# A change to a kernel

A Trainium2 kernel in Tile. Each change is traced through the code before it is run; then its result is given, and at the end why.

## The inputs

From the reference program:

~~~python
D_MODEL = 1024
BATCH = 1
SEQ = 512
DEPTH = 2
N_MIXERS = 2
N_GLA_LAYERS = (DEPTH + 1) // 2
N_ATTN_LAYERS = DEPTH // 2
GRID_W = 64
GLA_HEADS = 4
GLA_KEY_DIM = D_MODEL // 2
GLA_VAL_DIM = D_MODEL
GLA_DK = GLA_KEY_DIM // GLA_HEADS
GLA_DV = GLA_VAL_DIM // GLA_HEADS
GLA_GATE_RANK = 16
GLA_GATE_NORMALIZER = 16.0
GLA_CHUNK = 64
GLA_IN_DIM = 2 * GLA_KEY_DIM + 2 * GLA_VAL_DIM + 2 * GLA_GATE_RANK
ATTN_HEAD_DIM = 128
ATTN_Q_HEADS = D_MODEL // ATTN_HEAD_DIM
ATTN_KV_HEADS = 2
ATTN_GROUP = ATTN_Q_HEADS // ATTN_KV_HEADS
ATTN_QKV_DIM = (ATTN_Q_HEADS + 2 * ATTN_KV_HEADS) * ATTN_HEAD_DIM
QUERY_BLOCK = 128
ROPE_THETA = 10000.0
ROPE_PAIRS_PER_AXIS = ATTN_HEAD_DIM // 4
D_FF = 2816
CONV_WIDTH = 3
NORM_EPS = 1e-6
kernel_name = 'hybrid_gla_gqa2drope_convffn_encoder'
_drawn_inputs = setup_inputs
def setup_inputs(seed: int = 0) -> dict:
    key = jax.random.key(seed)
    ks = jax.random.split(key, 20)
    nrm = lambda k, shape, s: jax.random.normal(k, shape, jnp.float32) * s
    NG, NA = N_GLA_LAYERS, N_ATTN_LAYERS
    return {
        'x': nrm(ks[0], (BATCH, SEQ, D_MODEL), 1.0),
        'norm_mix': 1.0 + nrm(ks[1], (DEPTH, D_MODEL), 0.01),
        'norm_ffn': 1.0 + nrm(ks[2], (DEPTH, D_MODEL), 0.01),
        'gla_w_in': nrm(ks[3], (NG, D_MODEL, GLA_IN_DIM), D_MODEL ** -0.5),
        'gla_w_gate_up_f': nrm(ks[4], (NG, GLA_GATE_RANK, GLA_KEY_DIM), GLA_GATE_RANK ** -0.5),
        'gla_b_gate_f': nrm(ks[5], (NG, GLA_KEY_DIM), 0.1),
        'gla_w_gate_up_b': nrm(ks[6], (NG, GLA_GATE_RANK, GLA_KEY_DIM), GLA_GATE_RANK ** -0.5),
        'gla_b_gate_b': nrm(ks[7], (NG, GLA_KEY_DIM), 0.1),
        'gla_norm': 1.0 + nrm(ks[8], (NG, GLA_DV), 0.01),
        'gla_w_out': nrm(ks[9], (NG, GLA_VAL_DIM, D_MODEL), GLA_VAL_DIM ** -0.5),
        'attn_w_qkv': nrm(ks[10], (NA, D_MODEL, ATTN_QKV_DIM), D_MODEL ** -0.5),
        'attn_q_norm': 1.0 + nrm(ks[11], (NA, ATTN_HEAD_DIM), 0.01),
        'attn_k_norm': 1.0 + nrm(ks[12], (NA, ATTN_HEAD_DIM), 0.01),
        'attn_w_out': nrm(ks[13], (NA, ATTN_Q_HEADS * ATTN_HEAD_DIM, D_MODEL),
                          (ATTN_Q_HEADS * ATTN_HEAD_DIM) ** -0.5),
        'ffn_w_up': nrm(ks[14], (DEPTH, D_MODEL, 2 * D_FF), D_MODEL ** -0.5),
        'ffn_w_conv': nrm(ks[15], (DEPTH, CONV_WIDTH, 2 * D_FF), CONV_WIDTH ** -0.5),
        'ffn_b_conv': nrm(ks[16], (DEPTH, 2 * D_FF), 0.01),
        'ffn_w_down': nrm(ks[17], (DEPTH, D_FF, D_MODEL), D_FF ** -0.5),
    }
def setup_inputs(seed=0):
    import zlib
    import numpy as np
    out = dict(_drawn_inputs(seed))
    spreads = {}
    factors = {'norm_mix': 4.313,
     'norm_ffn': 5.795,
     'gla_b_gate_f': 2.853,
     'gla_b_gate_b': 2.903,
     'gla_norm': 8.0,
     'attn_q_norm': 38.552,
     'attn_k_norm': 45.035,
     'ffn_b_conv': 16.48}
    for name, (base, spread) in spreads.items():
        noise = np.random.default_rng([zlib.crc32(name.encode()), seed]).standard_normal(out[name].shape)
        drawn = base * np.exp(spread * noise) if base else spread * noise
        out[name] = __import__('jax').numpy.asarray(drawn.astype(out[name].dtype))
    for name, factor in factors.items():
        out[name] = (out[name] * factor).astype(out[name].dtype)
    return out
~~~

## The kernel

This version passes the check below.

~~~python
from contextlib import ExitStack
import concourse.bass as bass
from concourse import mybir
from concourse._compat import with_exitstack
from concourse.masks import make_identity, make_lower_triangular
F32 = mybir.dt.float32
F32R = mybir.dt.float32r
U8 = mybir.dt.uint8
AF = mybir.ActivationFunctionType
ALU = mybir.AluOpType
P = 128
S = 512
D = 1024
KC = D // P
NT = S // P
EPS = 1e-6
GH, DK, DV = 4, 128, 256
CHUNK = 64
QH, HD = 8, 128
DFF = 2816
FC = DFF // P
N_PARTS = 4
HS_LAG = 3
F_STEPS = 6
NORM_ON = 'dve'
QADD = 'dve'
LAGS = (3, 5)
GATES = ({1: 0, 2: 1, 4: 2, 5: 3, 7: 4}, {1: 5, 2: 6, 4: 7})
PC_NORM = 0
PC_BG = PC_NORM + 32
PC_QK = PC_BG + 8
PC_N = PC_QK + 4
@with_exitstack
def hybrid_encoder_kernel(
    ctx: ExitStack,
    tc,
    xT: bass.AP,
    par: bass.AP,
    conv: bass.AP,
    gla_norm: bass.AP,
    w_gate: bass.AP,
    rope: bass.AP,
    scan_mask: bass.AP,
    w_vg: bass.AP,
    w_r: bass.AP,
    w_kq: bass.AP,
    w_gout: bass.AP,
    w_akq: bass.AP,
    w_av: bass.AP,
    w_aout: bass.AP,
    w_up: bass.AP,
    w_down: bass.AP,
    out: bass.AP,
):
    nc = tc.nc
    pe, act, dve, pool, sync = nc.tensor, nc.scalar, nc.vector, nc.gpsimd, nc.sync
    mm = pe.matmul
    cp = ctx.enter_context(tc.tile_pool(name="cp", bufs=1))
    sp = ctx.enter_context(tc.tile_pool(name="sp", bufs=1))
    pp = ctx.enter_context(tc.tile_pool(name="pp", bufs=1, space=bass.MemoryType.PSUM))
    uid = [0]
    def nm(s):
        uid[0] += 1
        return f"{s}{uid[0]}"
    PS = {"acc": 2, "s": 3, "pt": 2, "po": 1}
    def bank(tag, n):
        return pp.tile([P, S], F32, tag=tag, bufs=PS[tag], name=nm(n))
    def pair(tag, bufs, dt, n):
        return sp.tile([P, 2 * S], dt, tag=tag, bufs=bufs, name=nm(n))
    def big(dt, n):
        return pair("g", 22, dt, n)
    def tmp(tag, n, w=S):
        return sp.tile([P, w], F32, tag=tag, bufs={"u": 4, "t": 6, "sq": 3}[tag], name=nm(n))
    def tiny(w, n, tag="tiny"):
        return sp.tile([P, 8], F32, tag=tag, bufs={"tiny": 36, "tiny2": 4}[tag], name=nm(n))[:, :w]
    x = [cp.tile([P, S], F32, name=f"x{c}") for c in range(KC)]
    prm = cp.tile([P, PC_N], F32, name="prm")
    class Weights:
        def __init__(self):
            self.todo, self.made, self.raw = [], {}, {}
        def add(self, src):
            for i in range(src.shape[0]):
                self.todo += [(src, i, 0), (src, i, 1)]
        def make(self, key):
            src, i, h = key
            if h == 0 and (id(src), i) not in self.raw:
                t = sp.tile([P, 4 * S], F32, tag="raw", bufs=2, name=nm("raw"))
                sync.dma_start(t, src[i])
                self.raw[id(src), i] = t
            r = self.raw[id(src), i][:, h * 2 * S : (h + 1) * 2 * S]
            hi, lo = pair("wh", 3, F32R, "wh"), pair("wl", 3, F32R, "wl")
            self.split(hi, lo, r, 2 if src is w_vg and i < 2 else 1)
            self.made[id(src), i, h] = (hi, lo)
        def split(self, hi, lo, r, pieces):
            n = 2 * S // pieces
            for q in range(pieces):
                sl = slice(q * n, (q + 1) * n)
                act.activation(hi[:, sl], r[:, sl], AF.Copy)
                dve.tensor_tensor(lo[:, sl], r[:, sl], hi[:, sl].bitcast(F32), ALU.subtract)
        def half(self, src, n):
            key = (id(src), n // 2, n % 2)
            while key not in self.made:
                self.make(self.todo.pop(0))
            if self.todo:
                self.make(self.todo.pop(0))
            return self.made.pop(key)
    W = Weights()
    up = [w_up[i] for i in range(2)]
    down = [w_down[i] for i in range(2)]
    for a in (w_vg, w_kq, w_gout, up[0], down[0]):
        W.add(a)
    qk_order = [w_akq[i : i + 1] for i in range(w_akq.shape[0])]
    for a in qk_order[:2] + [w_av] + qk_order[2:] + [w_aout, up[1], down[1]]:
        W.add(a)
    act.dma_start(prm, par)
    raw = [sp.tile([P, 4 * S], F32, tag="raw", bufs=2, name=f"first{i}") for i in range(2)]
    for c in range(KC):
        sync.dma_start(x[c], xT[c * P : (c + 1) * P, :])
        r = slice((c % 4) * S, (c % 4 + 1) * S)
        sync.dma_start(raw[c // 4][:, r], w_vg[c // 4, :, r])
        W.raw[id(w_vg), c // 4] = raw[c // 4]
    ident = cp.tile([P, P], F32, name="ident")
    make_identity(nc, ident)
    two = tmp("u", "two")
    dve.memset(two[:, :P], 2.0 ** -5)
    dve.memset(two[:, P : 2 * P], -(2.0 ** -6))
    warm = bank("po", "warm")
    for i in range(8):
        mm(warm[:, :P], two[:, :P], two[:, P : 2 * P], start=i == 0, stop=i == 7)
    halfneg = cp.tile([P, 8], F32, name="halfneg")
    dve.tensor_copy(halfneg, warm[:, :8])
    ones = cp.tile([P, 1], F32, name="ones")
    dve.memset(ones, 1.0 / D)
    bd = cp.tile([P, 2], F32, name="bd")
    dve.memset(bd, 0.0)
    dve.memset(bd[0:64, 0:1], 1.0 / HD)
    dve.memset(bd[64:128, 1:2], 1.0 / HD)
    def rsqrt_eps(src, w, n, scale=None, tag="tiny"):
        t = tiny(w, n, tag)
        if scale is None:
            dve.tensor_scalar(t, src, EPS, None, ALU.add)
        else:
            dve.tensor_scalar(t, src, scale, EPS, ALU.mult, ALU.add)
        r = tiny(w, n, tag)
        pool.tensor_tensor(r, t, halfneg[:, :w], ALU.pow)
        return r
    def bcast_rows(cols):
        ps = bank("po", "bc")
        for j in range(NT):
            mm(ps[:, j * P : (j + 1) * P], cols[j], ident, start=True, stop=True)
        return ps
    class Norm:
        def __init__(self, idx):
            self.idx = idx
            self.ss = None
            self.hl = [None] * KC
            self.done = 0
        def chunk(self, c, late=False):
            w = prm[:, PC_NORM + self.idx * KC + c : PC_NORM + self.idx * KC + c + 1]
            t = pair("xhl", 8, F32R, "xhl")
            act.activation(t[:, :S], x[c], AF.Copy, scale=w)
            dve.scalar_tensor_tensor(t[:, S:], x[c], w, t[:, :S].bitcast(F32), ALU.mult, ALU.subtract)
            self.hl[c] = (t[:, :S], t[:, S:])
            if not late:
                self.square(c)
        def square(self, c):
            q = tmp("sq", "sq")
            act.activation(q, x[c], AF.Square)
            if self.ss is None:
                self.ss = q
            else:
                pool.tensor_tensor(self.ss, self.ss, q, ALU.add)
            self.done += 1
        def tokens(self):
            assert self.done == KC
            ps = bank("po", "ms")
            for j in range(NT):
                mm(ps[:, j : j + 1], self.ss[:, j * P : (j + 1) * P], ones, start=True, stop=True)
            r = rsqrt_eps(ps[:, :NT], NT, "rtok")
            self.rtok = cp.tile([P, NT], F32, name=nm("rtok"))
            dve.tensor_copy(self.rtok, r)
        def rows(self):
            b = bcast_rows([self.rtok[:, j : j + 1].to_broadcast([P, P]) for j in range(NT)])
            self.R = sp.tile([P, S], F32, tag="R", bufs=1, name=nm("R"))
            dve.tensor_copy(self.R, b)
    def mm3(ps, wh, wl, mh, ml, start, stop):
        mm(ps, wh, mh, start=start, stop=False)
        mm(ps, wh, ml, start=False, stop=False)
        mm(ps, wl, mh, start=False, stop=stop)
    def feature_steps(wh, wl, hl, ps):
        for k in range(KC):
            sl = slice(k * P, (k + 1) * P)
            mm3(ps, wh[:, sl], wl[:, sl], *hl[k], k == 0, k == KC - 1)
            yield
    def feature_tile(*a):
        for _ in feature_steps(*a):
            pass
    def token_steps(src, i0, hl, ps, width, per_half):
        for hf in range(KC // per_half):
            wh, wl = W.half(src, i0 + hf)
            for kk in range(per_half):
                k = hf * per_half + kk
                sl = slice(kk * width, (kk + 1) * width)
                for j in range(NT):
                    js = slice(j * P, (j + 1) * P)
                    xh, xl = hl[k][0][:, js], hl[k][1][:, js]
                    st, sp_ = k == 0, k == KC - 1
                    mm(ps[j][:, :width], xh, wh[:, sl], start=st, stop=False)
                    mm(ps[j][:, :width], xh, wl[:, sl], start=False, stop=False)
                    mm(ps[j][:, :width], xl, wh[:, sl], start=False, stop=sp_)
                yield
    def token_tiles(*a):
        for _ in token_steps(*a):
            pass
    def out_steps(src, hl, nxt):
        pss, ws = {}, {}
        def part(ng, ks):
            if ng not in pss:
                pss[ng] = [bank("s" if ng % 2 else "acc", "op") for _ in range(2)]
            for k in ks:
                hf, kk = divmod(k, 4)
                if (ng, hf) not in ws:
                    ws[ng, hf] = W.half(src, ng * 2 + hf)
                wh, wl = ws[ng, hf]
                for n in range(2):
                    sl = slice((kk * 2 + n) * P, (kk * 2 + n + 1) * P)
                    mm3(pss[ng][n], wh[:, sl], wl[:, sl], *hl[k], k == 0, k == KC - 1)
                yield
        def end(ng):
            for n in range(2):
                c = ng * 2 + n
                dve.tensor_tensor(x[c], x[c], pss[ng][n], ALU.add)
                if nxt is not None:
                    nxt.chunk(c)
        yield from part(0, range(6))
        yield from part(1, range(6))
        for ng in range(2):
            yield from part(ng, (6, 7))
            end(ng)
        for ng in (2, 3):
            yield from part(ng, range(KC))
            end(ng)
    def gla(norm, nxt):
        for c in range(KC):
            norm.chunk(c, late=True)
        gc = big(F32, "gconst")
        mfull = gc[:, 0 : S + 1]
        gnw = gc[:, 640 : 640 + DV]
        v = [big(F32, "v") for _ in range(NT)]
        g = [big(F32, "g") for _ in range(NT)]
        def seg(i, between=None):
            ps = [bank("acc" if j < 2 else "pt", "vg") for j in range(NT)]
            for n, _ in enumerate(token_steps(w_vg, i * 4, norm.hl, ps, S, 2)):
                if between is not None:
                    between(n)
            return ps
        def seg_out(ps, dst, h):
            for j in range(NT):
                o = dst[j][:, h * S : (h + 1) * S]
                r = norm.rtok[:, j : j + 1]
                dve.tensor_scalar(o, ps[j], r, None, ALU.mult)
        ps = seg(0)
        for c in range(KC):
            norm.square(c)
        norm.tokens()
        seg_out(ps, v, 0)
        sync.dma_start(mfull, scan_mask)
        sync.dma_start(gnw, gla_norm)
        smask = cp.tile([P, P], U8, name="smask")
        tri = gc[:, 896 : 896 + P]
        make_lower_triangular(nc, tri, val=1.0, diag=False)
        dve.tensor_copy(smask, tri)
        cw = cp.tile([P, 2 * 2 * FC * 4], F32, name="cw")
        rraw = sp.tile([P, KC * 32], F32, tag="sq", bufs=3, name="rraw")
        sync.dma_start(rraw, w_r)
        rwh = pair("wh", 3, F32R, "rwh")
        rwl = pair("wl", 3, F32R, "rwl")
        rv = rraw.rearrange("p (k o c) -> p k o c", k=KC, o=1).to_broadcast([P, KC, 4, 32])
        act.activation(rwh.rearrange("p (k o c) -> p k o c", k=KC, o=4), rv, AF.Copy)
        dve.tensor_tensor(rwl.rearrange("p (k o c) -> p k o c", k=KC, o=4), rv,
                          rwh.bitcast(F32).rearrange("p (k o c) -> p k o c", k=KC, o=4), ALU.subtract)
        graw = pair("xg", 1, F32, "graw") if False else sp.tile([P, 4 * S], F32, tag="raw", bufs=2, name="graw")
        for i in range(4):
            sync.dma_start(graw[i * 32 : (i + 1) * 32, : 2 * S], w_gate)
        gst = big(F32R, "gst")
        act.activation(gst, graw[:, : 2 * S], AF.Copy)
        dve.tensor_tensor(gst[64:128, :], graw[64:128, : 2 * S], gst[64:128, :].bitcast(F32), ALU.subtract)
        rp = bank("s", "rp")
        feature_tile(rwh, rwl, norm.hl, rp)
        norm.rows()
        rf = tmp("u", "rf")
        dve.tensor_tensor(rf, rp, norm.R, ALU.mult)
        rst = sp.tile([P, S], F32R, tag="u", bufs=4, name="rst")
        act.activation(rst, rf, AF.Copy)
        for lo in (32, 96):
            dve.tensor_tensor(rst[lo : lo + 32, :], rf[lo : lo + 32, :], rst[lo : lo + 32, :].bitcast(F32), ALU.subtract)
        EK, FQ, FK, DD = {}, {}, {}, {}
        act.preload_act_table_set("natural_log_exp_and_others")
        def gate(n):
                h, d = divmod(n, 2)
                z = bank("s", "z")
                col = (d * GH + h) * P
                mm(z, gst[:, col : col + P], rst, start=True, stop=True)
                b = prm[:, PC_BG + d * GH + h : PC_BG + d * GH + h + 1]
                a = tmp("u", "ga")
                act.activation(a, z, AF.Abs, bias=b)
                m = tmp("u", "gm")
                dve.tensor_scalar(m, z, b, 0.0, ALU.add, ALU.min)
                act.activation(a, a, AF.Exp, scale=-1.0)
                act.activation(a, a, AF.Ln, bias=1.0)
                pool.tensor_tensor(m, m, a, ALU.subtract)
                if d == 0:
                    dve.tensor_tensor_scan(a, mfull[:, 0:S], m, 0.0, ALU.mult, ALU.add)
                else:
                    dve.tensor_tensor_scan(a[:, ::-1], mfull[:, 1 : S + 1][:, ::-1], m[:, ::-1], 0.0,
                                           ALU.mult, ALU.add)
                e = big(F32, "ek")
                act.activation(e[:, :S], a, AF.Exp, scale=1.0 / 16)
                act.activation(e[:, S:], a, AF.Exp, scale=-1.0 / 16)
                tot = e[:, (63 if d == 0 else 0) : S : 64].rearrange("p (s o) -> p s o", o=2)
                fi, se = (0, 1) if d == 0 else (1, 0)
                fq, fk, dd = tiny(8, "fq"), tiny(8, "fk"), tiny(4, "dd")
                fq3 = fq.rearrange("p (s o) -> p s o", o=2)
                fk3 = fk.rearrange("p (s o) -> p s o", o=2)
                pool.memset(fq3[:, :, fi], 1.0)
                dve.tensor_copy(fq3[:, :, se], tot[:, :, fi])
                dve.tensor_copy(fk3[:, :, se], tot[:, :, se])
                dve.tensor_tensor(dd, tot[:, :, 0], tot[:, :, 1], ALU.mult)
                dve.tensor_copy(fk3[:, :, fi], dd)
                EK[h, d], FQ[h, d], FK[h, d], DD[h, d] = e, fq, fk, dd
        def some(at):
            return lambda n: gate(at[n]) if n in at else None
        seg_out(seg(1, some(GATES[0])), v, 1)
        seg_out(seg(2, some(GATES[1])), g, 0)
        seg_out(seg(3), g, 1)
        oh = [None] * KC
        def proj(h):
            kqt = big(F32, "kq")
            psk = bank("acc", "k")
            feature_tile(*W.half(w_kq, 2 * h), norm.hl, psk)
            dve.tensor_tensor(kqt[:, S:], psk, norm.R, ALU.mult)
            psq = bank("acc", "q")
            feature_tile(*W.half(w_kq, 2 * h + 1), norm.hl, psq)
            dve.scalar_tensor_tensor(kqt[:, :S], psq, DK ** -0.5, norm.R, ALU.mult, ALU.mult)
            return kqt
        def core(h, kqt, then):
            ends = []
            for d in range(2):
                e = EK[h, d]
                dve.tensor_tensor(e[:, :S], e[:, :S], kqt[:, :S], ALU.mult)
                dve.tensor_tensor(e[:, S:], e[:, S:], kqt[:, S:], ALU.mult)
                f = big(F32, "end")
                v3 = lambda t: t.rearrange("p (c t) -> p c t", t=CHUNK)
                bc = lambda t: t.rearrange("p (c o) -> p c o", o=1).to_broadcast([P, 8, CHUNK])
                dve.tensor_tensor(v3(f[:, :S]), v3(e[:, :S]), bc(FQ[h, d]), ALU.mult)
                pool.tensor_tensor(v3(f[:, S:]), v3(e[:, S:]), bc(FK[h, d]), ALU.mult)
                ends.append(f)
            at = tmp("t", "at")
            banks = []
            for d in range(2):
                e, f = EK[h, d], ends[d]
                b = bank("s", "in")
                for s in range(NT):
                    o = s * P
                    mm(b[:, o : o + P], e[:, S + o : S + o + P], e[:, o : o + P], start=True, stop=True)
                    ks, qs = (o, o + CHUNK) if d == 0 else (o + CHUNK, o)
                    pr = ks - o
                    mm(b[pr : pr + CHUNK, qs : qs + CHUNK], e[:, S + ks : S + ks + CHUNK],
                       f[:, qs : qs + CHUNK], start=True, stop=True)
                banks.append(b)
            act.activation(at, banks[0], AF.Copy)
            at3 = at.rearrange("p (s c) -> p s c", c=P)
            msk = smask.rearrange("p (o c) -> p o c", o=1).to_broadcast([P, NT, P])
            dve.copy_predicated(at3, msk, banks[1].rearrange("p (s c) -> p s c", c=P))
            if then is not None:
                then()
            st = {}
            hs = slice(h * DV, (h + 1) * DV)
            for d in range(2):
                f = ends[d]
                order = [0, 1, 2] if d == 0 else [3, 2, 1]
                kt = bank("pt", "kt")
                for i, s in enumerate(order):
                    pe.transpose(kt[:, i * P : (i + 1) * P], f[:, S + s * P : S + (s + 1) * P], ident)
                kts = tmp("t", "kts")
                act.activation(kts[:, : 3 * P], kt[:, : 3 * P], AF.Copy)
                sa = tmp("t", "sa")
                sb = tmp("t", "sb") if d == 0 else st["b"]
                st["b"] = sb
                step = 1 if d == 0 else -1
                kv = bank("s", "kv")
                kv2 = bank("po", "kv2")
                place = [kv[:, :DV], kv[:, DV:], kv2[:, :DV]]
                slot = [sa[:, :DV], sa[:, DV:], sb[:, d * DV : (d + 1) * DV]]
                for i, s in enumerate(order):
                    mm(place[i], kts[:, i * P : (i + 1) * P], v[s][:, hs], start=True, stop=True)
                act.activation(slot[0], place[0], AF.Copy)
                for i in (1, 2):
                    dve.scalar_tensor_tensor(slot[i], slot[i - 1], DD[h, d][:, order[i] : order[i] + 1],
                                             place[i], ALU.mult, ALU.add)
                for i, s in enumerate(order):
                    st[d, s + step] = slot[i]
            oss = tiny(4, "oss")
            og = []
            for s in range(NT):
                if s % 2 == 0:
                    bo = bank("s", "o")
                po = bo[:, (s % 2) * DV : (s % 2 + 1) * DV]
                parts = [(at[:, s * P : (s + 1) * P], v[s][:, hs])]
                for d in range(2):
                    if (d, s) in st:
                        parts.append((ends[d][:, s * P : (s + 1) * P], st[d, s]))
                for i, (l, r) in enumerate(parts):
                    mm(po, l, r, start=i == 0, stop=i == len(parts) - 1)
                og.append(po)
            for s in range(NT):
                junk = tmp("sq", "junk", DV)
                act.activation(junk, og[s], AF.Square, accum_out=oss[:, s : s + 1])
            ors = rsqrt_eps(oss, NT, "ors", 1.0 / DV)
            for s in range(NT):
                dve.scalar_tensor_tensor(g[s][:, hs], og[s], ors[:, s : s + 1], g[s][:, hs], ALU.mult, ALU.mult)
        def tail(h):
            for c in (2 * h, 2 * h + 1):
                tp = bank("pt", "tp")
                for s in range(NT):
                    pe.transpose(tp[:, s * P : (s + 1) * P], g[s][:, c * P : (c + 1) * P], ident)
                t = pair("xhl", 8, F32R, "oT")
                act.activation(t[:, :S], tp, AF.Copy)
                dve.tensor_tensor(t[:, S:], tp, t[:, :S].bitcast(F32), ALU.subtract)
                oh[c] = (t[:, :S], t[:, S:])
        kqt = proj(0)
        for j in range(NT):
            act.activation(g[j], g[j], AF.Silu)
            pool.tensor_tensor(g[j].rearrange("p (h c) -> p h c", c=DV), g[j].rearrange("p (h c) -> p h c", c=DV),
                               gnw.rearrange("p (o c) -> p o c", o=1).to_broadcast([P, GH, DV]), ALU.mult)
        for h in range(GH):
            nxtk = proj(h + 1) if h + 1 < GH else None
            core(h, kqt, (lambda: tail(h - 1)) if h else None)
            kqt = nxtk
        sync.dma_start(cw, conv)
        osteps = out_steps(w_gout, oh, nxt)
        for _ in range(12):
            next(osteps)
        tail(GH - 1)
        for _ in osteps:
            pass
        return cw
    def ffn(layer, norm, cw, nxt):
        hl = []
        for m in range(FC):
            res, pss = [], []
            for t in range(2):
                ps = bank("s" if t else "acc", "up")
                feature_tile(*W.half(up[layer], 2 * m + t), norm.hl, ps)
                pss.append(ps)
                if m == 0 and t == 0:
                    norm.tokens()
                elif m == 0:
                    norm.rows()
            for t in range(2):
                ps = pss[t]
                cc = ((layer * 2 + t) * FC + m) * 4
                w = lambda i: cw[:, cc + i : cc + i + 1]
                u = tmp("u", "u")
                dve.tensor_tensor(u, ps, norm.R, ALU.mult)
                y = tmp("t", "y")
                act.activation(y, u, AF.Identity, scale=w(1), bias=w(3))
                dve.scalar_tensor_tensor(y[:, 1:], u[:, : S - 1], w(0), y[:, 1:], ALU.mult, ALU.add)
                dve.scalar_tensor_tensor(y[:, : S - 1], u[:, 1:], w(2), y[:, : S - 1], ALU.mult, ALU.add)
                res.append(y)
            act.activation(res[1], res[1], AF.Silu)
            pool.tensor_tensor(res[0], res[0], res[1], ALU.mult)
            t = big(F32R, "gu")
            act.activation(t[:, :S], res[0], AF.Copy)
            dve.tensor_tensor(t[:, S:], res[0], t[:, :S].bitcast(F32), ALU.subtract)
            hl.append((t[:, :S], t[:, S:]))
        cur = None
        for c in range(KC):
            ps = bank("acc", "dn")
            for k in range(FC):
                u = c * FC + k
                if u % 8 == 0:
                    cur = W.half(down[layer], u // 8)
                sl = slice((u % 8) * P, (u % 8 + 1) * P)
                mm3(ps, cur[0][:, sl], cur[1][:, sl], *hl[k], k == 0, k == FC - 1)
            dve.tensor_tensor(x[c], x[c], ps, ALU.add)
            if nxt is not None:
                nxt.chunk(c)
            else:
                sync.dma_start(out[c * P : (c + 1) * P, :], x[c])
    def attention(norm, nxt):
        act.preload_act_table_set("natural_log_exp_and_others")
        cs = big(F32, "rope")
        sync.dma_start(cs, rope)
        cos, sin = cs[:, :S], cs[:, S:]
        r2 = cp.tile([P, NT], F32, name="r2")
        def scale_tok(sq, extra, keep):
            ps = bank("pt", "hs")
            for j in range(NT):
                mm(ps[:, 2 * j : 2 * j + 2], sq[:, j * P : (j + 1) * P], bd, start=True, stop=True)
            t = tiny(8, "hs", "tiny2")
            t3 = t.rearrange("p (j e) -> p j e", e=2)
            bc = lambda a: a.rearrange("p (j o) -> p j o", o=1).to_broadcast([P, NT, 2])
            dve.tensor_tensor(t3, ps[:, :8].rearrange("p (j e) -> p j e", e=2), bc(r2), ALU.mult)
            r = rsqrt_eps(t, 8, "hr", tag="tiny2")
            o = cp.tile([P, 8], F32, name=nm(keep))
            dve.scalar_tensor_tensor(o.rearrange("p (j e) -> p j e", e=2), r.rearrange("p (j e) -> p j e", e=2),
                                     extra, bc(norm.rtok), ALU.mult, ALU.mult)
            return o
        def roped(i, wcol, extra, keep, tag="acc"):
            pa, pb = bank(tag, "A"), bank(tag, "B")
            yield from feature_steps(*W.half(qk_order[i], 0), norm.hl, pa)
            yield from feature_steps(*W.half(qk_order[i], 1), norm.hl, pb)
            qa, qb = tmp("sq", "qa"), tmp("sq", "qb")
            act.activation(qa, pa, AF.Square)
            act.activation(qb, pb, AF.Square)
            (pool if QADD == 'pool' else dve).tensor_tensor(qa, qa, qb, ALU.add)
            for _ in range(HS_LAG):
                yield
            sc = scale_tok(qa, extra, keep)
            wa, wb = prm[:, wcol : wcol + 1], prm[:, wcol + 1 : wcol + 2]
            t = [tmp("u", "rt") for _ in range(4)]
            for dst, src, w, tab in ((t[0], pa, wa, cos), (t[1], pb, wb, sin), (t[2], pa, wa, sin), (t[3], pb, wb, cos)):
                dve.scalar_tensor_tensor(dst, src, w, tab, ALU.mult, ALU.mult)
                if tag == "acc" and keep == "qsc":
                    yield
            res = []
            for e in range(2):
                r = slice(64 * e, 64 * e + 64)
                y = tmp("t", "ry")
                dve.tensor_tensor(y[0:64, :], t[0][r, :], t[1][r, :], ALU.subtract)
                pool.tensor_tensor(y[64:128, :], t[2][r, :], t[3][r, :], ALU.add)
                res.append(y)
                if tag == "acc" and keep == "qsc":
                    yield
            return res, sc
        def split(y, tile_):
            act.activation(tile_[:, :S], y, AF.Copy)
            dve.tensor_tensor(tile_[:, S:], y, tile_[:, :S].bitcast(F32), ALU.subtract)
        def whole(gen):
            while True:
                try:
                    next(gen)
                except StopIteration as e:
                    return e.value
        def kpair():
            ky, ksc = yield from roped(0, PC_QK + 2, 1.0, "ksc")
            kk = []
            for e in range(2):
                if e == 0:
                    yield
                ps = bcast_rows([ksc[:, 2 * j + e : 2 * j + e + 1].to_broadcast([P, P]) for j in range(NT)])
                dve.tensor_tensor(ky[e], ky[e], ps, ALU.mult)
                t = big(F32R, "k")
                split(ky[e], t)
                kk.append(t)
            return kk
        heads = {}
        def qpair(i, tag="acc"):
            ys, sc = yield from roped(1 + i, PC_QK, HD ** -0.5, "qsc", tag)
            for e in range(2):
                t = big(F32R, "q")
                split(ys[e], t)
                if tag == "acc" and e == 0:
                    yield
                heads[2 * i + e] = (t, sc, e)
        def run(gen, n):
            for _ in range(n):
                next(gen)
        kg, qg = kpair(), qpair(0, "s")
        run(kg, 16)
        norm.tokens()
        dve.tensor_tensor(r2, norm.rtok, norm.rtok, ALU.mult)
        run(qg, 4)
        run(kg, 1)
        run(qg, 2)
        run(kg, 1)
        run(qg, 8)
        kk = whole(kg)
        run(qg, 2)
        ps = [bank("acc" if j < 2 else "pt", "av") for j in range(NT)]
        vg2 = token_steps(w_av, 0, norm.hl, ps, 2 * HD, 4)
        run(vg2, 4)
        whole(qg)
        whole(vg2)
        vh, vl = big(F32R, "vh"), big(F32R, "vl")
        for j in range(NT):
            sl = slice(j * 256, (j + 1) * 256)
            act.activation(vh[:, sl], ps[j][:, :256], AF.Copy, scale=norm.rtok[:, j : j + 1])
            dve.scalar_tensor_tensor(vl[:, sl], ps[j][:, :256], norm.rtok[:, j : j + 1], vh[:, sl].bitcast(F32),
                                     ALU.mult, ALU.subtract)
        oh = [None] * QH
        probs, pts, pos = {}, {}, {}
        def scores(h, j):
            qt, sc, e = heads[h]
            kt = kk[h // 4]
            js = slice(j * P, (j + 1) * P)
            s = bank("s", "s")
            mm3(s, qt[:, js], qt[:, S + j * P : S + (j + 1) * P], kt[:, :S], kt[:, S:], True, True)
            scj = sc[:, 2 * j + e : 2 * j + e + 1]
            mx, nb, sm, rc = (tiny(1, n) for n in ("mx", "nb", "sm", "rc"))
            dve.reduce_max(mx, s, axis=mybir.AxisListType.X)
            dve.tensor_scalar(nb, mx, scj, -1.0, ALU.mult, ALU.mult)
            p = tmp("t", "p")
            act.activation(p, s, AF.Exp, scale=scj, bias=nb, accum_out=sm)
            dve.reciprocal(rc, sm)
            if NORM_ON == "act":
                act.activation(p, p, AF.Copy, scale=rc)
            elif NORM_ON == "dve":
                dve.tensor_scalar(p, p, rc, None, ALU.mult)
            else:
                pool.tensor_scalar(p, p, rc, 1.0, ALU.mult, ALU.mult)
            probs[h, j] = p
        def turn(h, j):
            hf, i = divmod(j, 2)
            if i == 0:
                pts[h, hf] = tuple(big(F32R, n).rearrange("p (k q) -> p k q", q=256) for n in ("pth", "ptl"))
            ph3, pl3 = pts[h, hf]
            p = probs.pop((h, j))
            tp = bank("pt", "pt")
            for k in range(NT):
                pe.transpose(tp[:, k * P : (k + 1) * P], p[:, k * P : (k + 1) * P], ident)
            isl = slice(i * P, (i + 1) * P)
            tp3 = tp.rearrange("p (k q) -> p k q", q=P)
            act.activation(ph3[:, :, isl], tp3, AF.Copy)
            dve.tensor_tensor(pl3[:, :, isl], tp3, ph3[:, :, isl].bitcast(F32), ALU.subtract)
        def mix(h, hf):
            ph3, pl3 = pts.pop((h, hf))
            vo = (h // 4) * HD
            if hf == 0:
                pos[h] = bank("po", "po")
            dst = pos[h][:, hf * 256 : (hf + 1) * 256]
            for k in range(NT):
                vsl = slice(k * 256 + vo, k * 256 + vo + HD)
                mm3(dst, vh[:, vsl], vl[:, vsl], ph3[:, k, :], pl3[:, k, :], k == 0, k == NT - 1)
            if hf == 1:
                t = big(F32R, "oT") if h < 4 else pair("xhl", 8, F32R, "oT")
                split(pos[h], t)
                oh[h] = (t[:, :S], t[:, S:])
        LAG, LAG2 = LAGS
        early = 0
        blocks = [(h, j) for h in range(QH) for j in range(NT)]
        filler = qpair(1)
        osteps = out_steps(w_aout, oh, nxt)
        for t in range(len(blocks) + LAG2):
            if t < len(blocks):
                h, j = blocks[t]
                if j == 0 and h % 2 == 0 and h:
                    whole(filler)
                    filler = qpair(h // 2 + 1) if h < 6 else None
                scores(h, j)
                if filler is not None:
                    for _ in range(F_STEPS):
                        next(filler, None)
            if LAG <= t < len(blocks) + LAG:
                turn(*blocks[t - LAG])
            if t >= LAG2:
                h, j = blocks[t - LAG2]
                if j % 2 == 1:
                    mix(h, j // 2)
                    if h == 5 and j == 3:
                        early = 12
            if t >= len(blocks) - 1 and early:
                n = min(early, 3)
                run(osteps, n)
                early -= n
        run(osteps, early)
        whole(osteps)
    norms = [Norm(i) for i in range(4)]
    nxt = lambda i: norms[i] if i < N_PARTS else None
    cw = gla(norms[0], nxt(1))
    if N_PARTS > 1:
        ffn(0, norms[1], cw, nxt(2))
    if N_PARTS > 2:
        attention(norms[2], nxt(3))
    if N_PARTS > 3:
        ffn(1, norms[3], cw, None)
    else:
        for c in range(KC):
            sync.dma_start(out[c * P : (c + 1) * P, :], x[c])
def _layout(inputs):
    import numpy as np
    i = {k: np.asarray(v) for k, v in inputs.items()}
    con = np.ascontiguousarray
    a = {}
    a["xT"] = con(i["x"][0].T)
    fm = lambda w: w.reshape(-1, P).T
    q, k = i["attn_q_norm"][0], i["attn_k_norm"][0]
    dup = lambda w: np.concatenate([w, w])[:, None]
    a["par"] = con(np.concatenate(
        [fm(i["norm_mix"][0]), fm(i["norm_ffn"][0]), fm(i["norm_mix"][1]), fm(i["norm_ffn"][1]),
         fm(i["gla_b_gate_f"][0]), fm(i["gla_b_gate_b"][0]),
         dup(q[:64]), dup(q[64:]), dup(k[:64]), dup(k[64:])], axis=1))
    cv = np.concatenate([i["ffn_w_conv"], i["ffn_b_conv"][:, None, :]], axis=1)
    a["conv"] = con(cv.reshape(2, 4, 2 * FC, P).transpose(3, 0, 2, 1).reshape(P, -1))
    a["gla_norm"] = con(np.broadcast_to(i["gla_norm"][0], (P, DV)))
    wg = np.zeros((32, 1024), np.float32)
    wg[:16, :512] = i["gla_w_gate_up_f"][0]
    wg[16:, 512:] = i["gla_w_gate_up_b"][0]
    a["w_gate"] = wg
    inv = (10000.0 ** (-np.arange(32) / 32)).astype(np.float32)
    row = np.repeat(np.arange(8, dtype=np.float32), 64)
    col = np.tile(np.arange(64, dtype=np.float32), 8)
    ang = np.concatenate([row[:, None] * inv, col[:, None] * inv], axis=1).T.astype(np.float64)
    ang = np.concatenate([ang, ang])
    a["rope"] = con(np.concatenate([np.cos(ang), np.sin(ang)], axis=1).astype(np.float32))
    sm = np.ones((P, S + 1), np.float32)
    sm[:, ::CHUNK] = 0.0
    a["scan_mask"] = sm
    w = i["gla_w_in"][0]
    ks = lambda m: m.reshape(m.shape[0] // P, P, -1)
    vg = ks(w[:, 1024:3072]).reshape(2, 4, P, 4, S)
    a["w_vg"] = con(vg.transpose(3, 0, 2, 1, 4).reshape(8, P, 4 * S))
    a["w_r"] = con(ks(w[:, 3072:]).transpose(1, 0, 2).reshape(P, KC * 32))
    qk = ks(w[:, :1024]).reshape(KC, P, 2, GH, P)[:, :, ::-1]
    a["w_kq"] = con(qk.transpose(3, 1, 2, 0, 4).reshape(GH, P, 4 * S))
    def outw(m):
        return con(ks(m).reshape(KC, P, 4, 2, P).transpose(2, 1, 0, 3, 4).reshape(4, P, 4 * S))
    a["w_gout"] = outw(i["gla_w_out"][0])
    w = i["attn_w_qkv"][0]
    def halves(m):
        n = m.shape[1] // 256
        t = m.reshape(KC, P, n, 2, 2, 64)
        return t.transpose(2, 1, 4, 0, 3, 5).reshape(n, P, 4 * S)
    a["w_akq"] = con(np.concatenate([halves(w[:, 1024:1280]), halves(w[:, :1024])]))
    a["w_av"] = con(ks(w[:, 1280:]).transpose(1, 0, 2).reshape(1, P, 4 * S))
    a["w_aout"] = outw(i["attn_w_out"][0])
    up = i["ffn_w_up"].reshape(2, KC, P, 2, FC, P)
    a["w_up"] = con(up.transpose(0, 4, 2, 3, 1, 5).reshape(2, FC, P, 4 * S))
    dn = i["ffn_w_down"].reshape(2, FC, P, KC, P)
    dn = dn.transpose(0, 3, 1, 2, 4).reshape(2, KC * FC // 16, 16, P, P)
    a["w_down"] = con(dn.transpose(0, 1, 3, 2, 4).reshape(2, -1, P, 4 * S))
    return a
def kernel(**inputs):
    import numpy as _np
    import concourse.bacc as _bacc
    import concourse.tile as _tile
    from concourse import mybir as _mybir
    from concourse.bass_utils import run_bass_kernel_spmd as _run
    nc = _bacc.Bacc("TRN2", target_bir_lowering=False, num_devices=1)
    arrays, args = {}, {}
    for name, a in _layout(inputs).items():
        arrays[f"in_{name}_dram"] = a
        args[name] = nc.dram_tensor(f"in_{name}_dram", a.shape, _mybir.dt.from_np(a.dtype), kind="ExternalInput").ap()
    args["out"] = nc.dram_tensor("out_0_dram", (D, S), _mybir.dt.from_np(_np.dtype("float32")), kind="ExternalOutput").ap()
    with _tile.TileContext(nc) as tc:
        hybrid_encoder_kernel(tc, **args)
    r = _run(nc, [arrays], core_ids=[0])
    return _np.ascontiguousarray(r.results[0]["out_0_dram"].T)[None]
~~~

## The check

Each version is built for the chip and then run in the instruction-level simulator with its race detector on. The run must end, and the outputs must be finite and agree with the reference within bounds. A version can fail by a data race, a semaphore race, a deadlock, NaN or inf, wrong values, a read of memory that it has not written, or a refusal by the build. The simulator fills memory that was never written with NaN and refuses most reads of bytes that still belong to an earlier tile. Tile gives a tile its slot at its first write; tiles of one tag take their slots in the order in which the code first writes them, while other ready work may be reordered; a deadlock over slots is found when the kernel is built.

## Change 1, to the kernel above

~~~diff
--- before.py
+++ after.py
@@ -20,6 +20,7 @@
 DFF = 2816
 FC = DFF // P
 N_PARTS = 4
+SEG_BANKS = (("acc", "acc", "pt", "pt"), ("s", "s", "s", "acc"), ("acc", "pt", "pt", "s"), ("s", "s", "acc", "acc"))
 HS_LAG = 3
 F_STEPS = 6
 NORM_ON = 'dve'
@@ -249,7 +250,7 @@
         v = [big(F32, "v") for _ in range(NT)]
         g = [big(F32, "g") for _ in range(NT)]
         def seg(i, between=None):
-            ps = [bank("acc" if j < 2 else "pt", "vg") for j in range(NT)]
+            ps = [bank(tag, "vg") for tag in SEG_BANKS[i]]
             for n, _ in enumerate(token_steps(w_vg, i * 4, norm.hl, ps, S, 2)):
                 if between is not None:
                     between(n)
@@ -285,7 +286,7 @@
         gst = big(F32R, "gst")
         act.activation(gst, graw[:, : 2 * S], AF.Copy)
         dve.tensor_tensor(gst[64:128, :], graw[64:128, : 2 * S], gst[64:128, :].bitcast(F32), ALU.subtract)
-        rp = bank("s", "rp")
+        rp = bank("po", "rp")
         feature_tile(rwh, rwl, norm.hl, rp)
         norm.rows()
         rf = tmp("u", "rf")
@@ -298,7 +299,7 @@
         act.preload_act_table_set("natural_log_exp_and_others")
         def gate(n):
                 h, d = divmod(n, 2)
-                z = bank("s", "z")
+                z = bank("po", "z")
                 col = (d * GH + h) * P
                 mm(z, gst[:, col : col + P], rst, start=True, stop=True)
                 b = prm[:, PC_BG + d * GH + h : PC_BG + d * GH + h + 1]
@@ -372,8 +373,6 @@
             at3 = at.rearrange("p (s c) -> p s c", c=P)
             msk = smask.rearrange("p (o c) -> p o c", o=1).to_broadcast([P, NT, P])
             dve.copy_predicated(at3, msk, banks[1].rearrange("p (s c) -> p s c", c=P))
-            if then is not None:
-                then()
             st = {}
             hs = slice(h * DV, (h + 1) * DV)
             for d in range(2):
@@ -400,6 +399,8 @@
                                              place[i], ALU.mult, ALU.add)
                 for i, s in enumerate(order):
                     st[d, s + step] = slot[i]
+            if then is not None:
+                then()
             oss = tiny(4, "oss")
             og = []
             for s in range(NT):
~~~

### Trace

1. The hunks, in order.
 - `SEG_BANKS` is new: four rows of four PSUM tags, indexed by segment.
 - `seg` takes its four `vg` banks from `SEG_BANKS[i]` instead of acc, acc, pt, pt.
 - `rp`, the low-rank gate projection, moves from tag "s" (3 slots) to tag "po" (1 slot).
 - `z` in `gate` moves from "s" to "po".
 - In `core`, `then()` moves from after `copy_predicated` to after the state loop over `d`.

2. PSUM space. `PS = {"acc": 2, "s": 3, "pt": 2, "po": 1}` is unchanged. Each bank is [128, 512] fp32, 2 KiB per partition, so the total is 8 banks of 8. No new tag appears, and the space fits.

3. Segment rows against slot counts. All four tiles of a segment are live together, because every k step writes all four j.
 - Row 0: acc 2, pt 2.
 - Row 1: s 3, acc 1.
 - Row 2: acc 1, pt 2, s 1.
 - Row 3: s 2, acc 2.
 No row asks for more than its tag holds. Row 1 needs all three s slots while gates run between its steps; with `z` on "po" the gates take no s slot. Each `seg_out` reads the earlier banks without needing a later segment's bank, so those waits end.

4. Segment 0 and the users of "po" so far. `warm` is read by `tensor_copy(halfneg, warm[:, :8])` and then released. `ms` in `norm.tokens()` is written by four matmuls and read by `rsqrt_eps(ps[:, :NT], ...)`; nothing later reads it. Both free the single slot without help from later code.

5. `rp` on "po". The first write is the k = 0 matmul of `feature_tile(rwh, rwl, norm.hl, rp)`, which starts with `start=True`. After `ms` is released, `rp` owns slot 0 of "po". Eight k steps of three matmuls finish it at k = 7. Its reader is not here; it comes after `norm.rows()`.

6. Does `norm.rows()` need the same slot? It calls `bcast_rows`, whose first line is `ps = bank("po", "bc")`, followed by four matmuls against `ident`. Tag "po" has one slot and tiles of the tag are first written in code order: `warm`, `ms`, `rp`, `bc`. The first matmul into `bc` must therefore have `rp`'s slot released.

7. When is `rp` released? Its release depends on all its accessors. The last is `dve.tensor_tensor(rf, rp, norm.R, ALU.mult)`, which also reads `norm.R`. `norm.R` is written by `dve.tensor_copy(self.R, b)`, where `b` is `bc`. The chain is:
 - `rf` needs `norm.R`.
 - `norm.R` needs `bc`'s matmuls.
 - `bc`'s matmuls need the po slot.
 - the po slot needs `rf` to have read `rp`.
 This closes on itself.

8. Can anything break the cycle? Could another copy of `rp` be read earlier? No line copies `rp` out before `rf`. Could `bc` be placed ahead of `rp`? The first writes within a tag keep code order, and `rp` comes first. Could `norm.R` have been filled before? `norms[0].rows()` is called only there. In the old code `rp` sat in "s" while `bc` took "po", so both could be live together. The cycle depends on no timing.

9. The gates' `z` on "po". `z` is read by `act.activation(a, z, AF.Abs, bias=b)` and `dve.tensor_scalar(m, z, b, 0.0, ...)`, with `a` and `m` in tag "u" (4 slots). Neither read needs a later po tile, so successive gates merely take turns. The matmul is `start=True, stop=True`, so each z overwrites its bank. No fault of its own.

10. The moved `then()`. `tail(h - 1)` reads `g[s]` columns of head h-1, written by the previous `core`, and takes "pt" banks. `kt` tiles in "pt" now come first; each is read by the copy into `kts` and freed. `tail` writes pairs of tag xhl: these slots wait on the `norm.hl` readers. For h = 1, `proj(2)` has been issued but `proj(3)` has not, and it still reads all eight `norm.hl` tiles; `tail(0)` writes an xhl tile first, before `proj(3)` in code. The slot waits for that later matmul. PE work queued behind `tail`'s second transpose pair can still be reordered when ready, and the two pt banks hold both `tp` tiles. Moving the call later does not lengthen that wait on an output needed by `proj(3)`. The build stops before this matters.

11. Weighing. The segment rows, `z` and the moved call show no earlier fault. The circular wait among `rp`, `bc`, `norm.R` and `rf` over the one "po" slot is certain on every schedule and lies ahead of all of them in the code. The forecast is a deadlock over slots, found while the kernel is being built.

Verdict before the run: it deadlocks (chance of passing: 2 in 100).

### Result

The version deadlocked.

~~~text
DeadlockException: Deadlock detected!
Tile bc51_364 (needed by I-365, InstMatmult from kernel.py::151) is waiting for a slot of tag 'po' of pool 'pp' (bufs=1); all of that tag's slots are held by rp50_339.
Tile raw157_950 (needed by I-951, InstDMACopy from kernel.py::89) is waiting for a slot of tag 'raw' of pool 'sp' (bufs=2); all of that tag's slots are held by raw144_826, raw149_884.
Tile wh147_856 (needed by I-858, InstActivation from kernel.py::99) is waiting for a slot of tag 'wh' of pool 'sp' (bufs=3); all of that tag's slots are held by wh136_762, wh142_798, wh145_828.
Tile vg141_797 (needed by I-811, InstMatmult from kernel.py::209) is waiting for a slot of tag 'acc' of pool 'pp' (bufs=2); all of that tag's slots are held by vg103_607, vg140_796.
If the tiles on a line above must be live at the same time, raise bufs= for their tag or give some of them another tag.
  line 747, in kernel: with _tile.TileContext(nc) as tc:
~~~

## Trying a fix

Steps 5 to 8 of the trace found this fault: `bc51_364`, needed by I-365 at line 151, waits for tag 'po' (bufs=1), held by `rp50_339`. A repair must keep `rp` and `bc` live together; returning only `rp` to "s" supplies that and leaves `z` on "po".

~~~diff
--- before.py
+++ after.py
@@ -287,5 +287,5 @@
         act.activation(gst, graw[:, : 2 * S], AF.Copy)
         dve.tensor_tensor(gst[64:128, :], graw[64:128, : 2 * S], gst[64:128, :].bitcast(F32), ALU.subtract)
-        rp = bank("po", "rp")
+        rp = bank("s", "rp")
         feature_tile(rwh, rwl, norm.hl, rp)
         norm.rows()
~~~

With `rp` in "s", `bc` takes the "po" slot that `ms` freed, `norm.R` is filled and `rf` releases `rp`. Segment 1 then gets its three "s" banks, and the gates take turns on "po" after `bc`. PSUM stays at 8 banks. The remaining risk is the moved `tail`: its two `tp` banks wait for `proj(h + 2)` to free "xhl" slots, but that projection needs only "acc", a "g" slot and weights. A pass is very likely. Chance of passing: 94 in 100.

The patched version passed the check.

The run confirms that moving `rp` alone ends the deadlock; the patched version was not run on a chip. The patch cures the fault for the check and gives up one part of the change, `rp` on "po"; segment 1's third "s" bank waits for `rf`. The forecast's "wait for `proj(h + 2)`" holds only for h = 1, as no `proj(4)` exists. The sentence "A repair must keep `rp` and `bc` live together" is too strict. `norm.rows()` needs only `rtok`, which `norm.tokens()` made earlier, so it could be called before `feature_tile(rwh, rwl, norm.hl, rp)`. Then `bc` is read into `norm.R` and released before the first write of `rp`, which can stay on `po`. That order was not run.

## Why change 1 failed

The deciding rule: a tile whose last read depends on a later tile of its own one-slot tag can never give up its slot. It follows from the slot counts in `PS` and from first writes of one tag keeping code order. Before the change, separate tags for `rp` and `bc` protected these lines. The patched version keeps `SEG_BANKS`, `z` on `po` and the later `then()`, so none of these is the cause.

On a chip. The build stops while the instructions are being ordered, so no program exists and nothing reaches a chip.

The trace in hindsight. The forecast was right. Step 7 decided it, and step 8 closed the ways out by tag order; both hold. Recounted: the four `SEG_BANKS` rows ask for at most three `s`, two `acc` and two `pt`, which match `PS`; the tags add up to eight banks; the `po` order is `warm`, `ms`, `rp`, `bc`. The patched version settles the open doubts of steps 3, 9 and 10, since it keeps the segment rows, `z` on `po` and the moved `then()` together, and passes. Step 10 closed its `xhl` wait loosely, but the verdict did not rest on it. Step 11 is wrong that the circular wait lies ahead of all the segment rows in the code: segment 0, with row 0, comes before `rp`. That row has the old tags, so the verdict stands.

To carry over. When a tile moves to a tag with one slot, list every tile of that tag first written between its own first write and its last read, including those inside helpers such as `norm.rows()`. If any read or write of the moved tile depends on one of them, the slots deadlock.
